# A change to a kernel

A Trainium2 kernel in Tile. Each change is traced through the code before it is run; then its result is given, and at the end why.

## The inputs

From the reference program:

~~~python
D_MODEL = 1024
BATCH = 1
SEQ = 512
DEPTH = 2
CHUNK = 64
N_META = 16
N_HEADS_A = 8
HEAD_DIM = 64
D_A = N_HEADS_A * HEAD_DIM
N_IDX_HEADS = 8
IDX_DIM = HEAD_DIM
TOPK_MAX = 256
POOL_WINDOWS = (2, 4, 8, 16)
N_POOL_GROUPS = len(POOL_WINDOWS)
D_B = D_MODEL // 2
POOL_GROUP_DIM = D_B // N_POOL_GROUPS
Q_BLOCK = 128
ROPE_THETA = 10000.0
EPS = 1e-6
NEG_INF = -1e30
IN_WIDTHS = (D_A, HEAD_DIM, HEAD_DIM, D_A, D_B, D_B, N_IDX_HEADS * IDX_DIM, IDX_DIM, N_IDX_HEADS, 2 * D_MODEL)
D_IN = sum(IN_WIDTHS)
kernel_name = 'hybrid_dsa_pool_gated_block'
_drawn_inputs = setup_inputs
def setup_inputs(seed: int = 0) -> dict:
    key = jax.random.key(seed)
    ks = jax.random.split(key, 12)
    def nrm(k, shape, scale):
        return scale * jax.random.normal(k, shape, jnp.float32)
    return {
        'x': nrm(ks[0], (BATCH, SEQ, D_MODEL), 1.0),
        'meta_tokens': nrm(ks[1], (N_META, D_MODEL), 1.0),
        'norm_gain': 1.0 + nrm(ks[2], (DEPTH, D_MODEL), 0.05),
        'w_in': nrm(ks[3], (DEPTH, D_MODEL, D_IN), D_MODEL ** -0.5),
        'q_norm_gain': 1.0 + nrm(ks[4], (DEPTH, HEAD_DIM), 0.05),
        'k_norm_gain': 1.0 + nrm(ks[5], (DEPTH, HEAD_DIM), 0.05),
        'pool_w': nrm(ks[6], (DEPTH, N_POOL_GROUPS, POOL_GROUP_DIM, POOL_GROUP_DIM), POOL_GROUP_DIM ** -0.5),
        'pool_b': nrm(ks[7], (DEPTH, D_B), 0.02),
        'pool_scale': 1.0 + nrm(ks[8], (DEPTH, D_B), 0.1),
        'w_branch_a': nrm(ks[9], (DEPTH, D_A, D_MODEL), D_A ** -0.5),
        'w_branch_b': nrm(ks[10], (DEPTH, D_B, D_MODEL), D_B ** -0.5),
        'w_out': nrm(ks[11], (DEPTH, D_MODEL, D_MODEL), D_MODEL ** -0.5),
    }
def setup_inputs(seed=0):
    import zlib
    import numpy as np
    out = dict(_drawn_inputs(seed))
    spreads = {}
    factors = {'q_norm_gain': 8.0, 'k_norm_gain': 8.0, 'pool_b': 6.016}
    for name, (base, spread) in spreads.items():
        noise = np.random.default_rng([zlib.crc32(name.encode()), seed]).standard_normal(out[name].shape)
        drawn = base * np.exp(spread * noise) if base else spread * noise
        out[name] = jnp.asarray(drawn.astype(out[name].dtype))
    for name, factor in factors.items():
        out[name] = (out[name] * factor).astype(out[name].dtype)
    return out
~~~

## The kernel

This version passes the check below. Parts that the changes do not touch are left out, as marked.

~~~python
from collections import deque
from contextlib import ExitStack, nullcontext
import concourse.bass as bass
import concourse.tile as tile
from concourse import mybir
from concourse._compat import with_exitstack
F32 = mybir.dt.float32
F32R = mybir.dt.float32r
AF = mybir.ActivationFunctionType
OP = mybir.AluOpType
AX = mybir.AxisListType
D = 1024
KT = D // 128
T = 528
NM = 16
NH = 8
HD = 64
EPS = 1e-6
BIG = 1e30
TAKEN = -3e38
IDX_SCALE = (NH ** -0.5) * (HD ** -0.5)
TOK = [(0, 16), (16, 128), (144, 128), (272, 128), (400, 128)]
HB = 272
NCOL = 968
LB = 6
PB = 4
R_ATT = (1.95, 1.7)
FULL = 1.0
# ... lines 29 to 35 stand in the diff
QN = 2
R_IDX = 3
UF = 2
QI = 3
LEAD = 5
NK = [144, 272, 400, 528]
KPARTS = [[(0, 144)], [(0, 272)], [(0, 400)], [(0, 272), (272, 256)]]
KV = 200
class Metered:
    def __init__(self, engine, cost):
        self.engine, self.cost, self.us = engine, cost, 0.0
    def __getattr__(self, name):
# ... lines 48 to 70 left out
def tile_block(ctx: ExitStack, tc: tile.TileContext, x, meta, w_in, pool_w, w_a, w_b, w_out, rows, hgain, c_tab, out):
    nc = tc.nc
    act, gp = nc.scalar, nc.gpsimd
    pe, dve = Metered(nc.tensor, pe_cost), Metered(nc.vector, dve_cost)
    one = ctx.enter_context(tc.tile_pool(name="one", bufs=1))
    wpool = ctx.enter_context(tc.tile_pool(name="wpool", bufs=2))
    tmp = ctx.enter_context(tc.tile_pool(name="tmp", bufs=2))
# ... lines 78 to 82 left out
    def bank(tag, dt=F32):
        return psum.tile([128, 512], dt, tag=tag, name=tag, bufs=BANKS[tag])
# ... lines 85 to 89 left out
    for l in range(2):
        wi = w_rows(w_in[l], 0, w_in.shape[2])
        keep |= {len(chunks), len(chunks) + 2}
        chunks.append([(wi[:, :, 2176:2432], 0)])
        plain.add(len(chunks))
        chunks.append([(wi[:, :, 512:640], 0), (wi[:, :, 2688:2816], 128)])
        mb = [3784, 4040, 4296, 4552]
        order = [2432, 1664, 1920, 1408, 1152, 0, 640, 896, 256]
        chunks += [[(wi[:, :, c:c + 256], 0)] for c in order]
# ... lines 99 to 104 left out
    W = {"load": 0, "prep": 0, "use": 0}
    raws, ready = {}, {}
    def w_place():
        c = W["load"]
        W["load"] += 1
        kt = chunks[c][0][0].shape[1]
        raws[c] = [wpool.tile([128, kt // 2, 2048 // kt], F32, tag="raw", name="raw", bufs=4) for s in range(2)]
        return c
    def w_fetch(c, s):
        kt = chunks[c][0][0].shape[1]
        for src, o in chunks[c]:
            nc.sync.dma_start(raws[c][s][:, :, o:o + src.shape[2]], src[:, s * kt // 2:(s + 1) * kt // 2, :])
    def w_load():
        if W["load"] < len(chunks):
            c = w_place()
            for s in range(2):
                w_fetch(c, s)
# ... lines 122 to 129 left out
        return wpool.tile([128, 1024], F32R, tag="w", name="w", bufs=8)
    def w_prep_enqueue(casts_first=False, after=None):
        c = W["prep"]
        if c >= len(chunks):
            return
        W["prep"] += 1
# ... lines 136 to 149 left out
        def high(s):
            his[s] = split(0)
            act.copy(his[s], raws[c][s])
        def low(s):
            dve.tensor_sub(split(1), raws[c][s], f(his[s]))
# ... lines 155 to 157 left out
        def second():
# ... lines 159 to 181 left out
        else:
            prep_q.extend((lambda: high(0), second, lambda: low(1)))
    def mixed_prep(c):
        r0, r1 = raws[c]
        blk = {"a11": r0[:, :, 0:128], "a21": r0[:, :, 128:256], "a12": r1[:, :, 0:128], "a22": r1[:, :, 128:256]}
        src = {"a11": "a11", "a12": "a12", "a22": "a22", "s3": "a11", "s2": "s2", "s1": "a21", "s4": "a12"}
        ops = ready[c]
        def hi(n):
            t = w_tile().rearrange("p (s k e) -> p s k e", s=2, k=4)
            ops[n] = t
            act.copy(t[:, 0], blk[src[n]])
        def lo(n):
            dve.tensor_sub(ops[n][:, 1], blk[src[n]], f(ops[n][:, 0]))
# ... lines 195 to 202 left out
        def i2():
# ... lines 204 to 207 left out
            mix(dve, "a21", "a21", "a22", OP.add)
# ... lines 209 to 223 left out
        def i8():
            lo("a22")
            del raws[c]
            w_load()
# ... lines 228 to 237 left out
    def chunk(ahead=True):
        flush_prep()
        c = W["use"]
        W["use"] += 1
        if ahead:
            w_prep_enqueue()
        return ready.pop(c)
# ... lines 245 to 248 left out
    def later(fn, n=2):
        pend.append((count[0] + n, fn))
# ... lines 251 to 266 left out
    def group_done():
        count[0] += 1
        due = [p for p in pend if p[0] <= count[0]]
        for p in due:
            pend.remove(p)
        for p in due:
            p[1]()
        if prep_q and hold[0]:
            hold[0] -= 1
            prep_one()
        half_done()
        spare[0] += FULL * (pe.us - seen[0]) - (dve.us - seen[1])
        spare[0] = min(spare[0], CAP)
        seen[0], seen[1] = pe.us, dve.us
        while spare[0] > 0 and sel:
            before = dve.us
            try:
                next(sel[0])
            except StopIteration:
                sel.popleft()
            spare[0] -= dve.us - before
        seen[1] = dve.us
    def flush():
        while pend:
            pend.popleft()[1]()
    def drain():
        while fill:
            pump()
    consts = one.tile([128, NCOL], F32, name="consts")
    par = one.tile([32, 128], F32, name="par")
    start = one.tile([128, 2, D], F32, tag="D", name="start")
    junk, mt = start[:, 0, :], start[:16, 1, :]
    dma = nc.sync.dma_start
# ... lines 300 to 308 stand in the diff
                      c_tab[64:, 328:].rearrange("p (s t d) -> p s t d", s=2, t=5)[:, :, 1, :])
# ... lines 310 to 317 stand in the diff
    dve.tensor_copy(idle[:, :256], f(idle[:, :256]))
    def spin(n):
        ps = bank("d")
# ... lines 321 to 339 stand in the diff
    hmask = consts[:, 320:328]
    ctab = consts[:, 328:648].rearrange("p (t d) -> p t d", t=5)
    stab = consts[:, 648:968].rearrange("p (t d) -> p t d", t=5)
# ... lines 343 to 349 stand in the diff
    dram = ctx.enter_context(tc.tile_pool(name="dram", bufs=1, space=bass.MemoryType.DRAM))
    KK = one.tile([128, 2, T], F32R, name="KK")
    KI = {}
    V = one.tile([128, 4, 64], F32, name="V")
    VM = one.tile([16, 64], F32, name="VM")
    wab = one.tile([128, 3, NH], F32, name="wab")
    wsg = one.tile([128, 3, NH], F32, name="wsg")
    Cg = one.tile([128, 5, 64], F32, name="Cg")
    Sg = one.tile([128, 5, 64], F32, name="Sg")
    BV = one.tile([128, 4, 2, 64], F32, name="BV")
    RQ = one.tile([128, 4, NH], F32, name="RQ")
    qm = one.tile([128, NH, 16], F32R, name="qm")
    NR = one.tile([128, 4, NH], F32, name="NR")
    def small(n, name):
        return tmp.tile([128, n], F32, tag=f"sm{n}", name=name, bufs=6)
    def sheet(n, name):
        if n > HB:
            return tmp.tile([128, 544], F32, tag="L", name=name, bufs=LB)
        return tmp.tile([128, HB], F32, tag="tt", name=name, bufs=6)
    def tables(l, keys):
        if keys:
            gk = tmp.tile([128, 64], F32, tag="gk", name="gk", bufs=1)
            gp.tensor_scalar(gk, gains[:, 1, l], -0.125, None, op0=OP.mult)
        g = gk if keys else gains[:, 0, l]
        def bc(g):
            return g[:, None, :].to_broadcast([128, 5, 64])
        def sw(g):
            return g.rearrange("p (a d) -> p a d", a=2)[:, None, ::-1, :].to_broadcast([128, 5, 2, 32])
        s4 = stab.rearrange("p t (a d) -> p t a d", a=2)
        gp.tensor_tensor(Cg, ctab, bc(g), op=OP.mult)
        gp.tensor_tensor(Sg.rearrange("p t (a d) -> p t a d", a=2), s4, sw(g), op=OP.mult)
    def inv_rms(o, i, eng=gp):
        half = mhalf[:o.shape[0], :1].to_broadcast(list(o.shape))
        if i is not None:
            eng.tensor_scalar(o, i, EPS, None, op0=OP.add)
        return gp.tensor_tensor(o, o, half, op=OP.pow).ins
    hhi = one.tile([128, KT, T], F32R, name="hhi")
    hlo = one.tile([128, KT, T], F32R, name="hlo")
    H = hhi, hlo
    NF = [None]
    NM = []
    def norm_cols(l, rstd, tiles):
        a, b = TOK[tiles[0]][0], sum(TOK[tiles[-1]])
        rb = bank("a")
        for t in tiles:
            s, m = TOK[t]
            pe.transpose(rb[:, s - a:s - a + m], rstd[:m, t:t + 1].to_broadcast([m, 128]), ident[:m, :m])
        if a == 0:
            NF[0] = [one.tile([128, 4, T], F32, tag=tag, name="nf") for tag in ("Ahi", "Alo")]
        def column(k):
            dve.scalar_tensor_tensor(NF[0][k // 4][:, k % 4, a:b], RES[0][:, k, a:b],
                                     parT[:, l * 8 + k:l * 8 + k + 1], rb[:, :b - a], op0=OP.mult, op1=OP.mult)
        return column
    def norm_half(l, hf, rstd, lag=1, pool=(1, 3, 5, 7), done=False):
        a, n = (0, HB) if hf == 0 else (HB, T - HB)
        column = (lambda k: None) if done else norm_cols(l, rstd, (0, 1, 2) if hf == 0 else (3, 4))
        nf = [NF[0][k // 4][:, k % 4, a:a + n] for k in range(KT)]
        for k in range(KT + lag):
            if k < KT:
                column(k)
                end = act.copy(hhi[:, k, a:a + n], nf[k])
            if k >= lag:
                j = k - lag
                (gp if j in pool else dve).tensor_sub(hlo[:, j, a:a + n], nf[j], f(hhi[:, j, a:a + n]))
        return end.ins
    def by_columns(ps, n, passes):
        for p, (h, w) in enumerate(passes):
            for k in range(KT):
                j = slice(32 * (k % 4), 32 * (k % 4) + 32)
                pe.matmul(ps[j, :n], h(k), w(k), start=p == 0 and k < 4, stop=p == len(passes) - 1 and k >= 4,
                          skip_group_check=True)
    def meta_sum(ps, n, then):
        part = tmp.tile([128, HB], F32, tag="tt", name="part", bufs=6)
        act.copy(part[:, :n], ps[:, :n])
        def add():
            total = bank("a")
            pe.matmul(total[:16, :n], fold[:, :16], part[:, :n], start=True, stop=True)
            then(total)
        later(add, 1)
    def meta_queries(g, raw):
        ps = bank("d")
        by_columns(ps, 256, [(lambda k: NM[k // 4][:, k % 4, :], lambda k: raw[k // 4][:, k % 4, :])])
        dst = qm[:, 4 * g:4 * g + 4, :]
        later(lambda: meta_sum(ps, 256, lambda total: q_post(0, total, True, dst, g)), 1)
    def tok_group(t, w):
        e = 256
        s, m = TOK[t]
        ps = bank("d")
        for h in H:
            for k in range(KT):
                pe.matmul(ps[:m, :e], h[:, k, s:s + m], w[0][k][:, :e], start=k == 0 and h is hhi, stop=False)
                if h is hlo and k == 3:
                    half_done()
        for k in range(KT):
            pe.matmul(ps[:m, :e], hhi[:, k, s:s + m], w[1][k][:, :e], start=False, stop=k == KT - 1)
        return ps
    def plain_mm(ps, t, k, raw):
        s, m = TOK[t]
        pe.matmul(ps[:m, :KV], NF[0][k // 4][:, k % 4, s:s + m], raw[k // 4][:, k % 4, :KV], start=k == 0,
# ... lines 449 to 456 stand in the diff
        return pss
    def plain_group(t, raw):
        ps = bank("d")
        for k in range(KT):
            plain_mm(ps, t, k, raw)
            if k == 3:
                half_done()
        return ps
    def dense(w, mt_, a, n, rhs=H, kt=KT, late=False):
        ps = bank("d")
        c = slice(mt_ * 128, (mt_ + 1) * 128)
        steps = [(w[0], r, k) for k in range(kt) for r in rhs] + [(w[1], rhs[0], k) for k in range(kt)]
        if late:
            steps.sort(key=lambda e: e[2] == kt - 1 if late == "k" else e[1] is rhs[1])
        parts = max(n * kt // 1024, 1)
        for e, (ww, r, k) in enumerate(steps):
            pe.matmul(ps[:, :n], ww[k][:, c], r[:, k, a:a + n], start=e == 0, stop=e == len(steps) - 1)
            if (e + 1) % (len(steps) // parts) == 0 and e + 1 < len(steps):
                (group_done if (e + 1) * 4 // len(steps) == 2 and parts == 4 else half_done)()
        return ps
    def swapped(ap, h):
        return ap.rearrange("p (h a d) -> p h a d", h=h, a=2)[:, :, ::-1, :]
    def kv_post(l, t, ps):
        s, m = TOK[t]
        p2 = ps[:m, :256].rearrange("p (g c) -> p g c", g=2)[:, :, 0:64]
# ... lines 482 to 490 stand in the diff
        for g, (C, S) in enumerate(((Cg, Sg), (ctab, stab))):
            dve.tensor_tensor(v1[:, g], p2[:, g], C[:m, t], op=OP.mult)
            dve.tensor_tensor(t2[:m, 64 * g:64 * g + 64].rearrange("p (a d) -> p a d", a=2),
# ... lines 494 to 508 stand in the diff
                for h in range(NH):
                    dve.tensor_scalar(BV[:, h // 2, h % 2, :], rp[:, :64], hmask[:, h:h + 1], None, op0=OP.mult)
            later(meta_values, 3)
        gp.tensor_tensor(t1[:m, :128], t1[:m, :128], t2[:m, :128], op=OP.add)
        ks = tmp.tile([128, 4, 128], F32R, tag="P", name="ks", bufs=PB)
# ... lines 514 to 520 stand in the diff
        def trans():
            tp = bank("a", F32R)
            for j in range(4):
                pe.transpose(tp[:, j * 128:j * 128 + m], ks[:m, j, :], identr[:m, :m])
# ... lines 525 to 532 stand in the diff
        p3 = ps[:m, :256].rearrange("p (h d) -> p h d", h=4)
        t1 = tmp.tile([128, HB], F32, tag="tt", name="t1", bufs=6)
        t2 = tmp.tile([128, HB], F32, tag="tt", name="t2", bufs=6)
        v1 = t1[:m, :256].rearrange("p (h d) -> p h d", h=4)
        C, S = (Cg[:m, t], Sg[:m, t]) if normed else (ctab[:m, t], stab[:m, t])
        dve.tensor_tensor(v1, p3, C[:, None, :].to_broadcast([m, 4, 64]), op=OP.mult)
        dve.tensor_tensor(t2[:m, :256].rearrange("p (h a d) -> p h a d", h=4, a=2), swapped(ps[:m, :256], 4),
                          S.rearrange("p (a d) -> p a d", a=2)[:, None, :, :].to_broadcast([m, 4, 2, 32]), op=OP.mult)
        if normed:
            sq = tmp.tile([128, HB], F32, tag="tt", name="sq", bufs=6)
            act.activation(sq[:m, :256], ps[:m, :256], AF.Square, scale=HD ** -0.5)
            ss = small(4, "ss4")
            rq = small(4, "rq")
        def norms():
            dve.tensor_reduce(ss[:m], sq[:m, :256].rearrange("p (h d) -> p h d", h=4), axis=AX.X, op=OP.add)
            inv_rms(rq[:m] if t == 0 else RQ[:, t - 1, 4 * g:4 * g + 4], ss[:m], dve)
        if normed and t == 0:
            norms()
        gp.tensor_tensor(t1[:m, :256], t1[:m, :256], t2[:m, :256], op=OP.add)
# ... lines 552 to 555 left out
        def second():
            if normed and t == 0:
                dve.tensor_tensor(v1, v1, rq[:m, :, None].to_broadcast([m, 4, 64]), op=OP.mult)
            act.copy(qs[:m, :, 0:64], v1)
            if normed and t:
                norms()
        def third():
            dve.tensor_sub(qs[:m, :, 64:128], v1, f(qs[:m, :, 0:64]))
        def trans():
            tp = bank("a", F32R)
            for h in range(4):
                pe.transpose(tp[:, h * 128:h * 128 + m], qs[:m, h, :], identr[:m, :m])
            act.copy(dst, f(tp).rearrange("p (h c) -> p h c", h=4)[:, :, :m])
        later(second, 1)
        later(third, QN if normed else QI)
        later(trans, QN + 1 if normed else QI + 1)
    SC = {}
    def index_steps(i, g, qS):
        n = NK[i]
        for hh in range(4):
            h = 4 * g + hh
            r = tmp.tile([128, 544], F32, tag="L", name="r", bufs=LB)
            for o, w in KPARTS[i]:
                ps = bank("a")
# ... lines 580 to 582 left out
                act.activation(r[:, o:o + e], ps[:, :e], AF.Relu, scale=wab[:, i - 1, h:h + 1])
            later(lambda h=h, r=r: accumulate(i, h, r), 1)
            yield
    def accumulate(i, h, r):
        n = NK[i]
        if h == 0:
            SC[i] = tmp.tile([128, n], F32, tag=f"sc{i}", name=f"sc{i}", bufs=1)
            dve.tensor_scalar(SC[i], r[:, :n], wsg[:, i - 1, 0:1], 0.0, op0=OP.mult, op1=OP.add)
        else:
            dve.scalar_tensor_tensor(SC[i], r[:, :n], wsg[:, i - 1, h:h + 1], SC[i], op0=OP.mult, op1=OP.add)
        if h == NH - 1:
            dve.memset(SC[i][0:64, n - 64:n], -BIG)
            if i % 2:
                sel.append(topk_steps([i - 1, i]))
    X0 = {name: one.tile([128, n], F32, name=f"late_{name}") for name, n in (("w", NH), ("abs", 4), ("sign", 4))}
    def late_weights():
        wp = bank("a")
        w4 = X0["w"].rearrange("p (g a b) -> p a g b", g=2, a=2)
        for a in range(2):
            pe.matmul(wp[64 * a:64 * a + 64, :4].rearrange("p (g b) -> p g b", g=2), ident[:, 64:128], w4[:, a],
                      start=True, stop=True)
        act.activation(X0["abs"], wp[:, :4], AF.Abs, scale=IDX_SCALE)
        act.activation(X0["sign"], wp[:, :4], AF.Sign, scale=-1.0)
    def late_queries(g, raw, now):
        ps = bank("d")
        for k in range(KT):
            for a in range(2):
                pe.matmul(ps[64 * a:64 * a + 64, :128], NF[0][k // 4][:, k % 4, 80:144],
                          raw[k // 4][:, k % 4, 128 * a:128 * a + 128], start=k == 0, stop=k == KT - 1,
                          skip_group_check=True)
        def post():
            p3 = ps[:, :128].rearrange("p (h d) -> p h d", h=2)
            t1 = tmp.tile([128, HB], F32, tag="tt", name="t1", bufs=6)
            t2 = tmp.tile([128, HB], F32, tag="tt", name="t2", bufs=6)
            v1 = t1[:, :128].rearrange("p (h d) -> p h d", h=2)
            dve.tensor_tensor(v1, p3, ctab0[:, None, :].to_broadcast([128, 2, 64]), op=OP.mult)
            dve.tensor_tensor(t2[:, :128].rearrange("p (h a d) -> p h a d", h=2, a=2), swapped(ps[:, :128], 2),
                              stab0.rearrange("p (a d) -> p a d", a=2)[:, None, :, :].to_broadcast([128, 2, 2, 32]),
                              op=OP.mult)
            gp.tensor_tensor(t1[:, :128], t1[:, :128], t2[:, :128], op=OP.add)
            qs = tmp.tile([128, 2, 128], F32R, tag="P", name="qs", bufs=PB)
            dst = tmp.tile([128, 2, 128], F32R, tag="B", name="q0", bufs=8)
            def trans():
                tp = bank("a", F32R)
                for b in range(2):
                    pe.transpose(tp[:, b * 128:b * 128 + 128], qs[:, b, :], identr)
                act.copy(dst, f(tp)[:, :256].rearrange("p (h c) -> p h c", h=2))
            later(lambda: act.copy(qs[:, :, 0:64], v1), 1)
            later(lambda: dve.tensor_sub(qs[:, :, 64:128], v1, f(qs[:, :, 0:64])), QI)
            later(trans, QI + 1)
            later(lambda: fill.append(late_scores(g, dst)), FI - 1)
        if now:
            post()
        else:
            later(post, 1)
    def late_scores(g, q):
        n = NK[0]
        for b in range(2):
            r = tmp.tile([128, 544], F32, tag="L", name="r", bufs=LB)
            ps = bank("a")
# ... lines 643 to 645 left out
            act.activation(r[:, n - 1::-1], ps[:, :n], AF.Relu, scale=X0["abs"][:, e:e + 1])
            later(lambda e=e, r=r: late_sum(e, r), 1)
# ... lines 648 to 659 left out
        ps = bank("a")
# ... lines 661 to 684 left out
    def attention(ensure):
# ... lines 686 to 690 left out
                pms[i] = tmp.tile([128, NH, 16], F32, tag="pm", name="pm")
# ... lines 692 to 701 left out
        def soft(u):
# ... lines 703 to 706 left out
            for hh, pi, o, w, ps in st[u]:
# ... lines 708 to 710 left out
                dve.tensor_tensor_reduce(L[hh][:, o:o + e], ps[:, :e], SC[i][:, n - 1::-1] if i == 0 else SC[i][:, o:o + e], 1.0,
                                         3e38 if pi == 0 else mn[:, hh:hh + 1], op0=OP.add, op1=OP.min,
                                         accum_out=mn[:, hh:hh + 1])
            dve.tensor_tensor(mn, mn, RQ[:, i, 2 * j:2 * j + 2], op=OP.mult)
            for hh in range(2):
                h = 2 * j + hh
                act.activation(L[hh][:, :n], L[hh][:, :n], AF.Exp, scale=NR[:, i, h:h + 1], bias=mn[:, hh:hh + 1],
                               accum_out=sm[:, hh:hh + 1])
            st[u] = L, sm
        def scale(u):
# ... lines 721 to 729 left out
        def turn(u):
# ... lines 731 to 733 left out
            for b0 in range(1, i + 2, 2):
                bs = [b for b in (b0, b0 + 1) if b <= i + 1]
                tp = bank("a")
# ... lines 737 to 753 left out
        def meta_turn(i):
            tp = bank("a")
# ... lines 756 to 791 left out
    def meta_attn(qm):
        ps = bank("a")
# ... lines 794 to 806 left out
        tp = bank("a")
# ... lines 808 to 819 left out
    def sums_of_h(l, s0, n2):
        ts_ = one.tile([128, 2, 2, 4, T // 2], F32R, tag="R", name="hsum")
# ... lines 822 to 825 left out
        def sums(g):
# ... lines 827 to 831 left out
            dma(far[:, 0, g], a0)
            act.copy(ts_[:, 1, 0, k, :n2], a1)
            act.copy(ts_[:, 0, 0, k, :n2], b1)
        def lows(g):
            k = slice(2 * g, 2 * g + 2)
            a1, b0, b1 = nf[0][:, k, c1], nf[1][:, k, c0], nf[1][:, k, c1]
            dve.tensor_tensor(b0, b0, b1, op=OP.subtract)
            dma(far[:, 1, g], b0)
            dve.tensor_sub(ts_[:, 1, 1, k, :n2], a1, f(ts_[:, 1, 0, k, :n2]))
            dve.tensor_sub(ts_[:, 0, 1, k, :n2], b1, f(ts_[:, 0, 0, k, :n2]))
        back = {}
        def fetch(w, g):
            if (w, g) == (0, 1):
                back[w, g] = [(slice(k, k + 1), sheet(n2, "hsheet")[:, None, :n2]) for k in (2, 3)]
            else:
                t = tmp.tile([128, T], F32, tag="B", name="hsheet", bufs=8) if w == 0 else sheet(T, "hsheet")
                back[w, g] = [(slice(2 * g, 2 * g + 2), t[:, :2 * n2].rearrange("p (k c) -> p k c", k=2))]
            for k, t in back[w, g]:
                dma(t, far[:, w, g, k.start - 2 * g:k.stop - 2 * g])
        def high(w, g):
            if w == 0 and not t1_:
                t1_.append(one.tile([128, 2, 4, T // 2], F32R, tag="Alo", name="hsum1"))
            for k, t in back[w, g]:
                act.copy(H[0][:, k, c1] if w else t1_[0][:, 0, k, :n2], t)
# ... lines 856 to 867 left out
        operands = {
# ... lines 869 to 872 left out
            "s2": lambda s, k: ts_[:, 0, s, k, :n2],
            "s3": lambda s, k: ts_[:, 1, s, k, :n2],
# ... lines 875 to 877 left out
    ROLES = [(0, 1, 2), (2, 0, 1), (1, 2, 0)]
    NEEDS = {"a11": 1, "a12": 2, "s2": 4, "s1": 5, "s3": 6, "s4": 7, "a22": 8}
    def mix_gates(zb, ta, s0, n2, operands, splits, alos):
        base = popped[0] - progress[W["use"]]
        for q in range(8):
            c = W["use"]
            W["use"] += 1
            ops = ready[c]
            w_prep_enqueue()
            bs = [bank("d") for _ in range(3)]
            U, S, X = (bs[r] for r in ROLES[q % 3])
# ... lines 889 to 897 left out
            def end():
                done[0] += 1
                group_done()
                while prep_q and (popped[0] < base + 9 * q + LEAD + done[0] * 9 // 7 or (q == 7 and done[0] > 4)):
                    prep_one()
            def gate(eh, t, src, in_sheet):
                j = 2 * q + eh
                cs = slice(s0 + t * n2, s0 + (t + 1) * n2)
                if q < 4:
                    th = src if in_sheet else sheet(n2, "th")[:, :n2]
                    act.activation(th, src, AF.Tanh, scale=0.5)
                    d = zb[:, j, cs]
                    later(lambda: dve.scalar_tensor_tensor(d, th, 1.0, d, op0=OP.add, op1=OP.mult), 2)
                else:
                    act.activation(ta[j - KT][:, cs], src, AF.Tanh, scale=0.5)
            def total(eh, t, ps, part):
                o = sheet(n2, "c")[:, :n2]
                dve.tensor_tensor(o, ps[:, :n2], part, op=OP.add)
                gate(eh, t, o, True)
            def out(ps, name):
                o = sheet(n2, name)[:, :n2]
                act.copy(o, ps[:, :n2])
                return o
            if q >= 4:
                for j in (2 * q - KT, 2 * q + 1 - KT):
                    ta[j] = tmp.tile([128, T], F32, tag="B", name="ta", bufs=8)
# ... lines 924 to 926 left out
            product(X, "a12", True)
# ... lines 928 to 930 left out
            total(0, 0, X, p1)
            end()
            product(S, "s1", True)
            p5 = out(S, "p5")
            end()
            if q == 7:
                alos()
            product(U, "s3", False)
            total(1, 1, U, p5)
            end()
            product(S, "s4", False)
            end()
            product(U, "a22", False)
            total(0, 1, S, u)
            gate(1, 0, U[:, :n2], False)
# ... lines 946 to 1002 stand in the diff
    for l in range(2):
        full = [(0, 0, HB, 0), (1, HB, T - HB, 0)]
        halves = full if l == 0 else [(1, 16, T - 16, 0)]
        KI[0] = one.tile([128, 2, T], F32R, tag="C", name="KI")
        kept = dram.tile([128, KT, T], F32, name="kept0") if l == 0 else rows_kept
        def turn_rows(k):
            t = room[0][:, k % 4]
            dve.transpose(t, RES[0][:, k, 16:])
            rows_ = rows_kept.rearrange("(b i) f -> i b f", i=32)
            def leave():
                for a in range(4):
                    dma(rows_[:, :, k * 128 + 32 * a:k * 128 + 32 * a + 32],
                        t[32 * a:32 * a + 32].rearrange("p (b j) -> p b j", j=32))
            later(leave, 1)
        rate[0] = R_IDX
        def index_queries(t, g, w):
            qi = tmp.tile([128, 4, 128], F32R, tag="B", name="qi", bufs=8)
            ps = tok_group(t, w)
# ... lines 1021 to 1034 stand in the diff
        group_done()
        turns = deque(range(4, KT))
# ... lines 1037 to 1046 stand in the diff
            else:
                index_queries(t, 0, w)
            if l and t > 2:
                turn_rows(turns.popleft())
            group_done()
            if (what, t) == ("k", 4):
                del raws[kv]
                w_load()
                w_prep_enqueue(True, halved)
        w = chunk()
        for t in range(1, 5):
            if t == 1:
                late_chunk(1, early_raw + 2)
            else:
                index_queries(t, 1, w)
            for k in (2 * t - 2, 2 * t - 1) if l == 0 else ():
                dma(kept[:, k, :], RES[0][:, k, :])
            group_done()
        s0, n2 = (0, T // 2) if l == 0 else (16, (T - 16) // 2)
        early, late, last_sum, operands = sums_of_h(l, s0, n2)
        def queries(g):
            w = chunk()
            for t in range(1, 5):
                dst = QS[t - 1, g] = tmp.tile([128, 4, 128], F32R, tag="B", name="qq", bufs=8)
                ps = tok_group(t, w)
                later(lambda t=t, ps=ps, dst=dst: q_post(t, ps, True, dst, g), 1)
                group_done()
        tables(l, False)
        sb = one.tile([128, 4, T], F32, tag="D", name="silb")
        for c in range(2):
            w = chunk()
            for mi in range(2):
                j = 2 * c + mi
                for hf, a, n, o in halves:
                    ps = dense(w, mi, a, n)
                    th = sheet(n, "th")
                    act.activation(th[:, :n], ps[:, :n], AF.Tanh, scale=0.5)
                    later(lambda th=th, ps=ps, j=j, a=a, n=n: dve.scalar_tensor_tensor(
                        sb[:, j, a:a + n], th[:, :n], 1.0, ps[:, :n], op0=OP.add, op1=OP.mult), 1)
                    group_done()
                    if hf and early:
# ... lines 1088 to 1090 left out
        mhi = one.tile([128, 4, T], F32R, tag="Ahi", name="mhi")
        mlo = one.tile([128, 4, T], F32R, tag="Alo", name="mlo")
        def finish(j, u, cur):
            dve.scalar_tensor_tensor(cur[:, 16:544], cur[:, 16:544], 1.0 / (2 << j), u[:, 16:544], op0=OP.mult,
                                     op1=OP.subtract)
        def mix(j, u, pj, l=l, pw=pw, sb=sb, mhi=mhi, mlo=mlo, halves=halves):
            b = parT[:, 16 + 4 * l + j:17 + 4 * l + j]
            s = psc[:, 4 * l + j:4 * l + j + 1]
            pss = []
            for hf, a, n, o in halves:
                ps = bank("a")
                pe.matmul(ps[:, :n], pw[:, j, :], pj[:, 16 + a:16 + a + n], start=True, stop=True)
                pss.append(ps)
            def second():
                for (hf, a, n, o), ps in zip(halves, pss):
                    d = sb[:, j, a:a + n]
                    dve.scalar_tensor_tensor(d, ps[:, :n], b, d, op0=OP.add, op1=OP.mult)
                    act.activation(mhi[:, j, a:a + n], d, AF.Copy, scale=s)
            def third():
                for hf, a, n, o in halves:
                    dve.scalar_tensor_tensor(mlo[:, j, a:a + n], sb[:, j, a:a + n], s, f(mhi[:, j, a:a + n]),
                                             op0=OP.mult, op1=OP.subtract)
            later(second, 1)
            later(third, 2)
        drain()
        for c in (1, 0):
            w = chunk()
            for mi in (1, 0):
                j = 2 * c + mi
                u = tmp.tile([128, 544], F32, tag="L", name="u", bufs=LB)
                gp.memset(u[:, 0:16], 0.0)
                for hf, a, n, o in full:
                    ps = dense(w, mi, a, n)
                    act.copy(u[:, 16 + a:16 + a + n], ps[:, :n])
                    group_done()
                cur, other = u, None
                for e in range(j + 1):
# ... lines 1128 to 1130 left out
                    gp.tensor_tensor(nxt[:, lo_:544], cur[:, lo_:544], cur[:, lo_ - d:544 - d], op=OP.add)
                    other = cur if cur is not u else None
                    cur = nxt
                gp.tensor_tensor(cur[:, 16:32], cur[:, 16:32], rect[:, j, :], op=OP.mult)
                later(lambda j=j, u=u, cur=cur: finish(j, u, cur), UF + j // 2)
                later(lambda j=j, u=u, cur=cur: mix(j, u, cur), UF + 1 + j // 2)
        zb = one.tile([128, KT, T], F32, tag="C", name="zb")
        ta = {}
        queries(0)
        sa = one.tile([128, 4, T], F32, tag="D", name="sila")
        SIL["a"] = sa
        for c in range(2):
            w = chunk()
            for mi in range(2):
                j = 2 * c + mi
                for hf, a, n, o in halves:
                    ps = dense(w, mi, a, n)
                    th = sheet(n, "th")
                    act.activation(th[:, :n], ps[:, :n], AF.Tanh, scale=0.5)
                    later(lambda th=th, ps=ps, j=j, a=a, n=n: dve.scalar_tensor_tensor(
                        sa[:, j, a:a + n], th[:, :n], 1.0, ps[:, :n], op0=OP.add, op1=OP.mult), 1)
                    group_done()
# ... lines 1153 to 1163 left out
        fill.append(attend())
# ... lines 1165 to 1199 left out
        for c in range(2):
            w = chunk()
            for mi in range(4):
# ... lines 1203 to 1215 left out
                if c == 0:
                    if mi == 0:
                        RES[0] = one.tile([128, KT, T] if l == 0 else [128, 4, D], F32, tag="R", name="res")
# ... lines 1219 to 1223 left out
        if l == 0:
# ... lines 1225 to 1237 left out
                        t = tmp.tile([128, HB], F32, tag="tt", name="tq", bufs=6)
# ... lines 1239 to 1241 left out
                        t = last[hf] = tmp.tile([128, HB], F32, tag="tt", name="tl", bufs=6)
# ... lines 1243 to 1256 left out
            room[0] = one.tile([128, 4, 512], F32, tag="D", name="turned")
# ... lines 1258 to 1274 left out
            hooks = {0: lambda: stats(1), 1: lambda: norm_half(1, 1, mm, KT)}
# ... lines 1276 to 1288 left out
                    ot = tmp.tile([128, HB], F32, tag="tt", name="ot", bufs=6)
# ... lines 1290 to 1293 left out
_OUT = (1, 512, 1024)
# ... lines 1295 to 1317 left out
def kernel(**inputs):
# ... lines 1319 to 1324 left out
    rows = [np.asarray(inputs[n]).reshape(-1, 128) for n in ('norm_gain', 'pool_b', 'pool_scale')]
    heads = [np.asarray(inputs[n]).reshape(-1) for n in ('q_norm_gain', 'k_norm_gain')]
    given += [("rows", np.concatenate(rows)), ("head_gains", np.concatenate(heads)), ("tables", _tables())]
    for name, a in given:
        arrays[f"in_{name}_dram"] = a
        args.append(nc.dram_tensor(f"in_{name}_dram", a.shape, mybir.dt.from_np(a.dtype), kind="ExternalInput").ap())
    args.append(nc.dram_tensor("out_0_dram", _OUT, F32, kind="ExternalOutput").ap())
# ... lines 1332 to 1335 left out
~~~

## The check

Each version is built for the chip and then run in the instruction-level simulator with its race detector on. The run must end, and the outputs must be finite and agree with the reference within bounds. A version can fail by a data race, a semaphore race, a deadlock, NaN or inf, wrong values, a read of memory that it has not written, or a refusal by the build. The simulator fills memory that was never written with NaN and refuses most reads of bytes that still belong to an earlier tile. Tile gives a tile its slot at its first write; tiles of one tag take their slots in the order in which the code first writes them, while other ready work may be reordered; a deadlock over slots is found when the kernel is built.

## Change 1, to the kernel above

~~~diff
--- before.py
+++ after.py
@@ -29,7 +29,6 @@
 CAP = 1.5
 W0 = 16
 W1 = 4
-W2 = 3
 LAG0 = 2
 LAG2 = 3
 FI = 6
@@ -300,9 +299,8 @@
     xt = one.tile([128, 4, D], F32, tag="C", name="xt")
     dma(consts[:, :128], c_tab[:, :128])
     dma(xt[:, 0, :], x[0, 0:128, :])
-    dma(xt[:, 1, :], x[0, 128:256, :])
+    act.dma_start(par, rows)
     act.dma_start(mt, meta)
-    act.dma_start(par, rows)
     late_tab = one.tile([128, 2, 64], F32, name="late_tab")
     for a in range(2):
         act.dma_start(late_tab[64 * a:64 * a + 64],
@@ -310,8 +308,6 @@
     warm = one.tile([128, 1], F32, name="warm")
     ones = one.tile([128, 1], F32, name="ones")
     dve.memset(ones, 1.0)
-    mhalf = one.tile([128, 1], F32, name="mhalf")
-    dve.memset(mhalf, -0.5)
     act.activation(warm, ones, AF.Exp)
     idle = tmp.tile([128, 544], F32R, tag="L", name="idle", bufs=LB)
     dve.memset(f(idle[:, :256]), 0.0)
@@ -321,19 +317,16 @@
         for _ in range(n):
             pe.matmul(ps[:, :256], idle[:, :128], idle[:, :256], start=True, stop=True)
     spin(W0)
-    roused = one.tile([128, 1], F32, name="roused")
-    gp.tensor_scalar(roused, ones, EPS, None, op0=OP.add)
-    gp.tensor_tensor(roused, roused, mhalf, op=OP.pow)
     gains = one.tile([128, 2, 2, 64], F32, name="gains")
     first, kv = w_place(), w_place()
-    w_fetch(kv, 0)
-    w_fetch(kv, 1)
+    for s in range(2):
+        w_fetch(kv, s)
+    for t in range(1, 4):
+        dma(xt[:, t, :], x[0, t * 128:(t + 1) * 128, :])
     dma(consts[:, 128:], c_tab[:, 128:])
     dma(gains, bass.AP(tensor=hgain.tensor, offset=hgain.offset, ap=[[0, 128], [128, 2], [64, 2], [1, 64]]))
     for s in range(2):
         w_fetch(first, s)
-    for t in range(2, 4):
-        dma(xt[:, t, :], x[0, t * 128:(t + 1) * 128, :])
     ident = consts[:, 0:128]
     rect = consts[:, 128:192].rearrange("p (g c) -> p g c", g=4)
     repl = consts[:16, 192:320]
@@ -343,7 +336,12 @@
     ctab0, stab0 = late_tab[:, 0], late_tab[:, 1]
     identr = one.tile([128, 128], F32R, name="identr")
     act.copy(identr, ident)
+    mhalf = one.tile([128, 1], F32, name="mhalf")
+    dve.memset(mhalf, -0.5)
     parT = one.tile([128, 32], F32, name="parT")
+    rowed = one.tile([128, 6, 5], F32, name="rowed")
+    RR = rowed[:, 0:2, :].rearrange("p a t -> p t a")
+    ss0, e0, hr, ir = (rowed[:, i] for i in range(2, 6))
     fold = one.tile([128, 32], F32, name="fold")
     psc = one.tile([128, 8], F32, name="psc")
     RES = [one.tile([128, KT, T], F32, tag="R", name="res")]
@@ -449,8 +447,8 @@
                   stop=k == KT - 1)
     def plain_trio(raw, mid):
         pss = [bank("v"), bank("d"), bank("d")]
-        for t in (1, 2):
-            for k in range(KT):
+        for k in range(KT):
+            for t in (1, 2):
                 plain_mm(pss[t], t, k, raw)
         mid()
         by_columns(pss[0], KV, [(lambda k: NF[0][k // 4][:, k % 4, 0:32], lambda k: raw[k // 4][:, k % 4, :KV])])
@@ -482,9 +480,14 @@
         sq = tmp.tile([128, 64], F32, tag="tt", name="sq", bufs=6)
         ss = small(1, "ss")
         act.activation(sq[:m], ps[:m, 0:64], AF.Square, scale=HD ** -0.5, accum_out=ss[:m])
-        rk = small(1, "rk")
-        with tc.issue_after(first_root[0]) if l == 0 else nullcontext():
+        if l == 0:
+            act.activation(ss[:m], ss[:m], AF.Relu, bias=e0[:m, t:t + 1])
+            gp.tensor_tensor(RR[:m, t, 0:1], ss[:m], mhalf[:m], op=OP.pow)
+            half, raised, plain_ = hr[:m, t:t + 1], ir[:m, t:t + 1], RR[:m, t, 1:2]
+        else:
+            rk = small(1, "rk")
             inv_rms(rk[:m], ss[:m])
+            half, raised, plain_ = 0.5, IDX_SCALE, 1.0
         t1 = tmp.tile([128, HB], F32, tag="tt", name="t1", bufs=6)
         t2 = tmp.tile([128, HB], F32, tag="tt", name="t2", bufs=6)
         v1 = t1[:m, :128].rearrange("p (g d) -> p g d", g=2)
@@ -494,15 +497,15 @@
                               p2[:, g].rearrange("p (a d) -> p a d", a=2)[:, ::-1, :],
                               S[:m, t].rearrange("p (a d) -> p a d", a=2), op=OP.mult)
         if t:
-            act.activation(V[:, t - 1, :], ps[:, 64:128], AF.Copy, scale=0.5)
+            act.activation(V[:, t - 1, :], ps[:, 64:128], AF.Copy, scale=half)
             if t == 1:
-                act.copy(X0["w"], ps[:, 192:200])
-                later(late_weights, 3)
+                act.activation(X0["w"], ps[:, 192:200], AF.Copy, scale=plain_)
+                later(late_weights, 1)
             else:
-                act.activation(wab[:, t - 2], ps[:, 192:200], AF.Abs, scale=IDX_SCALE)
+                act.activation(wab[:, t - 2], ps[:, 192:200], AF.Abs, scale=raised)
                 act.activation(wsg[:, t - 2], ps[:, 192:200], AF.Sign)
         else:
-            act.activation(VM, ps[:m, 64:128], AF.Copy, scale=0.5)
+            act.activation(VM, ps[:m, 64:128], AF.Copy, scale=half)
             def meta_values():
                 rp = bank("a")
                 pe.matmul(rp[:, :64], repl, VM, start=True, stop=True)
@@ -514,7 +517,10 @@
         k4 = ks[:m].rearrange("p (g a) (b d) -> p g a b d", g=2, b=2)
         b1 = v1[:, :, None, :].to_broadcast([m, 2, 2, 64])
         def second():
-            dve.tensor_scalar(t1[:m, :64], t1[:m, :64], rk[:m], None, op0=OP.mult)
+            if l == 0:
+                dve.tensor_tensor(v1, v1, RR[:m, t, :, None].to_broadcast([m, 2, 64]), op=OP.mult)
+            else:
+                dve.tensor_scalar(t1[:m, :64], t1[:m, :64], rk[:m], None, op0=OP.mult)
             act.copy(k4[:, :, 0], b1)
         def third():
             dve.tensor_sub(k4[:, :, 1], b1, f(k4[:, :, 0]))
@@ -525,8 +531,8 @@
             t4 = f(tp).rearrange("p (g j c) -> p g j c", g=2, j=2)
             act.copy(KK[:, :, s:s + m], t4[:, 0, :, :m])
             act.copy(KI[0][:, :, s:s + m], t4[:, 1, :, :m])
-        later(second, 1)
-        later(third, 2)
+        later(second, 1 if l else 2)
+        later(third, 2 if l else 3)
         later(trans, 4)
     def q_post(t, ps, normed, dst, g=0):
         s, m = TOK[t]
@@ -946,57 +952,80 @@
             end()
             splits()
             ready.pop(c)
-    ss0 = one.tile([128, 5], F32, name="ss0")
-    rstd = one.tile([128, 5], F32, name="rstd0")
     dve.memset(ss0, 1.0)
-    first_root = [None]
-    def x_half(hf, after=None):
-        a, n = (0, HB) if hf == 0 else (HB, T - HB)
-        ts_ = (0, 1, 2) if hf == 0 else (3, 4)
-        raised = None
-        for t in ts_:
-            s, m = TOK[t]
-            src = mt if t == 0 else xt[:, t - 1, :]
-            if t == 2:
-                dve.tensor_tensor_reduce(RES[0].rearrange("p k t -> p (k t)")[:, :D], src, src, 1.0 / D, 0.0,
-                                         op0=OP.mult, op1=OP.add, accum_out=ss0[:m, t:t + 1])
-            else:
-                with tc.issue_after(after) if after else nullcontext():
-                    squared = act.activation(junk[:m], src, AF.Square, scale=D ** -0.5, accum_out=ss0[:m, t:t + 1]).ins
-        for c in (slice(0, 2), slice(2, 3)) if hf == 0 else (slice(3, 5),):
-            with tc.issue_after(raised) if raised else nullcontext():
-                raised = inv_rms(rstd[:, c], ss0[:, c])
-        first_root[0] = raised
-        for t in (1, 0, 2) if hf == 0 else ts_:
-            s, m = TOK[t]
-            src = mt if t == 0 else xt[:, t - 1, :]
-            kk = KT if t == 0 else 4
-            for k0 in range(0, KT, kk):
-                tp = bank("v" if t == 0 else "a")
-                for k in range(kk):
-                    c = (k0 + k) * 128
-                    pe.transpose(tp[:, k * m:(k + 1) * m], src[:, c:c + 128], ident[:m, :m])
-                with tc.issue_after(squared):
-                    (act.copy if (t, k0) in ((1, 4), (2, 0), (2, 4), (3, 4), (4, 4)) else dve.tensor_copy)(
-                        RES[0][:, k0:k0 + kk, s:s + m], tp[:, :kk * m].rearrange("p (k c) -> p k c", k=kk))
-    x_half(0)
-    tp = bank("d")
-    pe.transpose(tp[:, :32], par, ident[:32, :32])
-    dve.tensor_copy(parT, tp[:, :32])
-    spin(W1)
-    first_tile = norm_cols(0, rstd, (0, 1))
-    spin(W2)
-    second_tile = norm_cols(0, rstd, (2,))
-    for column in (first_tile, second_tile):
+    def x_rows(t):
+        return mt if t == 0 else xt[:, t - 1, :]
+    def x_turn(t):
+        s, m = TOK[t]
+        kk = KT if t == 0 else 4
+        for k0 in range(0, KT, kk):
+            tp = bank("v" if t == 0 else "a")
+            for k in range(kk):
+                c = (k0 + k) * 128
+                pe.transpose(tp[:, k * m:(k + 1) * m], x_rows(t)[:, c:c + 128], ident[:m, :m])
+            (act.copy if k0 else dve.tensor_copy)(
+                RES[0][:, k0:k0 + kk, s:s + m], tp[:, :kk * m].rearrange("p (k c) -> p k c", k=kk))
+    def x_roots(tiles):
+        for t in tiles:
+            m = TOK[t][1]
+            act.activation(junk[:m], x_rows(t), AF.Square, scale=D ** -0.5, accum_out=ss0[:m, t:t + 1])
+        c = slice(tiles[0], tiles[-1] + 1)
+        inv_rms(RR[:, c, 1], ss0[:, c])
+        gp.tensor_scalar(e0[:, c], ss0[:, c], EPS, EPS * EPS, op0=OP.mult, op1=OP.add)
+    def row_scales(tiles):
+        c = slice(tiles[0], tiles[-1] + 1)
+        dve.tensor_scalar(hr[:, c], RR[:, c, 1], 0.5, None, op0=OP.mult)
+        dve.tensor_scalar(ir[:, c], RR[:, c, 1], IDX_SCALE, None, op0=OP.mult)
+    def gained(s):
+        w = raws[kv][s][:, :, :KV]
+        dve.tensor_tensor(w, w, parT[:, 4 * s:4 * s + 4, None].to_broadcast([128, 4, KV]), op=OP.mult)
+    def x_mm(ps, t, ks):
+        s, m = TOK[t]
+        for k in ks:
+            pe.matmul(ps[:m, :KV], RES[0][:, k, s:s + m], raws[kv][k // 4][:, k % 4, :KV], start=k == 0,
+                      stop=k == KT - 1)
+    def first_keys():
+        tp = bank("d")
+        pe.transpose(tp[:, :32], par, ident[:32, :32])
+        dve.tensor_copy(parT, tp[:, :32])
+        x_roots((0, 1))
+        x_turn(1)
+        gained(0)
+        x_turn(0)
+        spin(W1)
+        pss = [None, bank("d"), bank("d")]
+        x_mm(pss[1], 1, range(4))
+        gained(1)
+        column = norm_cols(0, RR[:, :, 1], (0, 1))
         for k in range(KT):
             column(k)
-    halved = norm_half(0, 0, rstd, KT, (), True)
-    for b in range(2):
-        NM.append(tmp.tile([128, 4, 32], F32, tag="pm", name="nm"))
-        act.copy(NM[b], NF[0][b][:, :, 0:32])
-    dve.tensor_scalar(psc, parT[:, 24:32], 0.5, None, op0=OP.mult)
-    dve.tensor_reduce(fold, ident.rearrange("p (j c) -> p c j", j=4), axis=AX.X, op=OP.add)
-    tables(0, True)
+        x_mm(pss[1], 1, range(4, KT))
+        x_roots((2,))
+        x_turn(2)
+        dve.tensor_scalar(psc, parT[:, 24:32], 0.5, None, op0=OP.mult)
+        dve.tensor_reduce(fold, ident.rearrange("p (j c) -> p c j", j=4), axis=AX.X, op=OP.add)
+        pss[0] = bank("v")
+        by_columns(pss[0], KV, [(lambda k: RES[0][:, k, 0:32], lambda k: raws[kv][k // 4][:, k % 4, :KV])])
+        column = norm_cols(0, RR[:, :, 1], (2,))
+        for k in range(4):
+            column(k)
+        x_turn(3)
+        for k in range(4, KT):
+            column(k)
+        x_roots((3, 4))
+        tables(0, True)
+        x_mm(pss[2], 2, range(KT))
+        row_scales((0, 1, 2))
+        halved = norm_half(0, 0, None, KT, (1, 3, 5, 7), True)
+        for b in range(2):
+            NM.append(tmp.tile([128, 4, 32], F32, tag="pm", name="nm"))
+            act.copy(NM[b], NF[0][b][:, :, 0:32])
+        x_turn(4)
+        return pss, halved
+    def x_group(t):
+        ps = bank("d")
+        x_mm(ps, t, range(KT))
+        later(lambda: kv_post(0, t, ps), 1)
     hooks = {0: lambda: None}
     rows_kept = dram.tile([T - 16, D], F32, name="kept1")
     room = [None]
@@ -1021,14 +1050,13 @@
             later(lambda: q_post(t, ps, False, qi), 1)
             later(lambda: fill.append(index_steps(t - 1, g, qi)), FI)
         kv = W["use"] + 1
-        pss = plain_trio(raws[kv], hooks[0])
+        early_raw = W["use"]
         if l == 0:
-            w_prep_enqueue(True)
-        early_raw = W["use"]
-        w = chunk()
-        W["use"] += 1
-        if l == 0:
-            x_half(1, halved)
+            pss, halved = first_keys()
+        else:
+            pss = plain_trio(raws[kv], hooks[0])
+            w = chunk()
+            W["use"] += 1
         for t in (1, 2):
             later(lambda t=t, ps=pss[t]: kv_post(l, t, ps), 1)
         later(lambda ps=pss[0]: meta_sum(ps, KV, lambda total: kv_post(l, 0, total)), 1)
@@ -1037,10 +1065,33 @@
         def late_chunk(g, c, now=False):
             late_queries(g, raws.pop(c), now)
             w_load()
-        late_chunk(0, early_raw, True)
-        halved = norm_half(0, 1, rstd, KT) if l == 0 else hooks[1]()
-        group_done()
-        for what, t in (("q", 2), ("k", 3), ("k", 4), ("q", 3), ("q", 4)):
+        if l == 0:
+            x_group(3)
+            group_done()
+            w_prep_enqueue(True)
+            w = chunk()
+            W["use"] += 1
+            column = norm_cols(0, RR[:, :, 1], (3, 4))
+            row_scales((3, 4))
+            x_group(4)
+            group_done()
+            for k in range(KT):
+                column(k)
+            late_chunk(0, early_raw, True)
+            del raws[kv]
+            w_load()
+            halved = norm_half(0, 1, None, KT, (1, 3, 5, 7), True)
+            group_done()
+            index_queries(2, 0, w)
+            group_done()
+            w_prep_enqueue(True, halved)
+            order = ("q", 3), ("q", 4)
+        else:
+            late_chunk(0, early_raw, True)
+            halved = hooks[1]()
+            group_done()
+            order = ("q", 2), ("k", 3), ("k", 4), ("q", 3), ("q", 4)
+        for what, t in order:
             if what == "k":
                 ps = plain_group(t, raws[kv])
                 later(lambda t=t, ps=ps: kv_post(l, t, ps), 1)
~~~

### Trace

1. The diff in order.
   - Constant `W2` goes.
   - DMA order: `par` now precedes `mt` on the ACT queue. The `xt` rows 1 to 3 move behind the `kv` fetches.
   - The early `mhalf` and the `roused` warm-up go. `mhalf` returns after `identr`.
   - New tile `rowed` [128, 6, 5] F32 is cut into `RR` (rows 0, 1), `ss0` (2), `e0` (3), `hr` (4) and `ir` (5).
   - `plain_trio` swaps its two loops.
   - `kv_post` in layer 0 uses `e0`, `RR`, `hr` and `ir`, and `second` and `third` run one group later there.
   - `x_half` gives way to `x_turn`, `x_roots`, `row_scales`, `gained`, `x_mm`, `first_keys` and `x_group` (tags "v", "a", "d").
   - The layer loop takes a new branch at l == 0.

2. DMA order and removed names. `par` is read by `pe.transpose(tp[:, :32], par, ident[:32, :32])` in `first_keys`, after `act.dma_start(par, rows)`; Tile orders the read after the DMA. `mt` and each `xt` row are also written before their traced readers. `roused`, `first_root`, `rstd` and `x_half` are not read by any printed added line. `mhalf` is read only by `inv_rms` and `kv_post`, both called after its `dve.memset(mhalf, -0.5)`. This closes.

3. Is the algebra of the unnormalised keys sound? `gained(s)` multiplies `raws[kv][s][:, :, :200]` by `parT[:, 4s:4s+4]`, which are the layer-0 gains for k = 4s..4s+3. `x_mm` then gives y, with the true projection r·y. `e0 = EPS*ss0 + EPS*EPS` equals EPS·(ss0+EPS) = EPS/r². So `(ss + e0)^-0.5 · y` equals the normed key. The index key needs r, which is `RR[:, t, 1]`. V needs r/2, which is `hr`; |w| needs r·IDX_SCALE, which is `ir`; the sign needs neither, as r > 0. The formulas hold if every scale is filled.

4. Operand rules. `act.activation(ss, ss, AF.Relu, bias=e0[:m, t:t+1])` takes a [P,1] bias, which the Trainium skill's ScalarE page allows. `scale=half` as a [P,1] operand is allowed by the same page. Among the GpSimd operands are `ss`, `mhalf`, `RR`, `ss0` and `e0`, all in SBUF. `gained` has both inputs in SBUF and starts at partition 0. No operand is refused on the printed lines.

5. PSUM tags in `first_keys`. Tag "d": the `par` transpose tile is read by the copy to `parT`, the `spin(W1)` bank follows, then `pss[1]` is first written by `x_mm(pss[1], 1, range(4))`, and `pss[2]` by `x_mm(pss[2], 2, ...)`. Tag "v": `x_turn(0)` writes 8·16 = 128 columns and is copied out before `pss[0]` is written. Tag "a": `rb` of `norm_cols(..., (2,))` is held across `x_turn(3)`, whose two tiles are each copied out. The BANKS counts are left out, so no total can be formed. Nothing printed shows a cycle.

6. Who fills the columns of `rowed` before each read? `dve.memset(ss0, 1.0)` fills only row 2. `x_roots((0, 1))`, `x_roots((2,))` and `x_roots((3, 4))` write `RR[:, c, 1]` and `e0[:, c]`, so rows 1 and 3 are full by the end of `first_keys`. `RR[:m, t, 0:1]` is written in `kv_post` itself before `second` reads it. Rows 4 and 5 are written only by `row_scales`: `first_keys` calls `row_scales((0, 1, 2))`, so `hr[:, 0:3]` and `ir[:, 0:3]` are set there. The loop body later calls `row_scales((3, 4))`. Does any `kv_post` for t = 3 come before it?

7. Following the counts. `later` does `pend.append((count[0] + n, fn))`. `group_done` first does `count[0] += 1`, then runs each entry with `p[0] <= count[0]`. Let count be C after `first_keys`. The loop appends `kv_post` for t = 1 and t = 2 and `meta_sum` with due C+1. Then:
   - `x_group(3)` issues its eight matmuls and appends `kv_post(0, 3, ps)` with due C+1.
   - `group_done()` raises count to C+1 and runs all four entries, `kv_post(0, 3, ps)` among them.
   - Only afterwards come `w_prep_enqueue(True)`, `chunk()`, `norm_cols(...)` and `row_scales((3, 4))`.

8. What that `kv_post` reads at t = 3. `half, raised, plain_ = hr[:m, t:t + 1], ir[:m, t:t + 1], RR[:m, t, 1:2]` selects `hr[:, 3:4]` and `ir[:, 3:4]`. The reads are not deferred: `act.activation(V[:, t - 1, :], ps[:, 64:128], AF.Copy, scale=half)` and `act.activation(wab[:, t - 2], ps[:, 192:200], AF.Abs, scale=raised)` are traced directly in the body, not in `second` or `third`. Tile tracks dependencies in traced order, so the later `row_scales((3, 4))` is a writer after these readers; it must wait for them and cannot feed them.

9. Could those bytes hold a value anyway? `rowed` is one tile in `one` with its own default tag, and `hr` is row 4, touched nowhere else in the printed lines. The earlier slices `c = slice(0, 3)` stop before column 3. So column 3 of rows 4 and 5 is unwritten, NaN in the simulator. The activations that write V block 2 (`V[:, 2, :]`) and `wab[:, 1]` read it.

10. The other tiles by the same count. t = 1 and t = 2 read columns 1 and 2, filled in `first_keys`. The t = 0 entry runs from `meta_sum`, one group later, with column 0 filled. t = 4 is issued by `x_group(4)` after `row_scales((3, 4))`, so column 4 is filled. Only tile 3 is caught.

11. The remaining layer-0 lines. `raws[kv]` is deleted after `x_group(4)`, its last reader; the final loop with `order = ("q", 3), ("q", 4)` never reaches the `("k", 4)` deletion again. `late_chunk(0, early_raw, True)` reads `NF` columns 80..143, written by the columns of tiles (0, 1). `late_weights` at lag 1 reads `X0["w"]`, written in `kv_post(1)` just before. These close.

12. Weighing. The read of `hr[:, 3:4]` and `ir[:, 3:4]` before any write is certain on every schedule, since the traced order fixes it. The forecast is a failure by a read of never-written memory.

Verdict before the run: it reads memory that it has not written, or goes out of bounds (chance of passing: 5 in 100).

### Result

The version deadlocked.

~~~text
DeadlockException: Deadlock detected!
Tile raw_673 (needed by I-675, InstDMACopy from kernel.py::115) is waiting for a slot of tag 'raw' (without tag= or offset=, a tile's tag is its name) of pool 'wpool' (bufs=4); all of that tag's slots are held by raw_464, raw_465, raw_468, raw_469.
Tile t2_458 (needed by I-460, InstTensorTensor from kernel.py::50) is waiting for a slot of tag 'tt' of pool 'tmp' (bufs=6); all of that tag's slots are held by t1_316, t1_331, t1_365, t1_379, t1_421, t1_457.
If the tiles on a line above must be live at the same time, raise bufs= for their tag or give some of them another tag.
  line 1383, in kernel: with tile.TileContext(nc) as tc:
~~~

## Trying a fix

`t2_458` is the second `tt` tile of `post` in `late_chunk(0, early_raw, True)`. The six holders are the `t1` of `kv_post` for tiles 1, 2, 0, 3 and 4, then `post`'s own `t1_457`. Counting the retained `group_done()` before `turns`, those posts run at groups 1, 1, 2, 2 and 3. With `third` now three groups later, the first release is group 4, traced behind this immediate `post` on DVE. `raw_673` likely waits for preparation behind that stall. The post must follow group 4's releases; deferring it keeps the new key lags. Separately, steps 7 and 8 stand despite the missed group: tile 3 reads `hr` and `ir` before `row_scales((3, 4))`; one five-tile fill in `first_keys` mends that.

~~~diff
--- before.py
+++ after.py
@@ -1016,5 +1016,5 @@
         tables(0, True)
         x_mm(pss[2], 2, range(KT))
-        row_scales((0, 1, 2))
+        row_scales((0, 1, 2, 3, 4))
         halved = norm_half(0, 0, None, KT, (1, 3, 5, 7), True)
         for b in range(2):
@@ -1073,10 +1073,9 @@
             W["use"] += 1
             column = norm_cols(0, RR[:, :, 1], (3, 4))
-            row_scales((3, 4))
             x_group(4)
             group_done()
             for k in range(KT):
                 column(k)
-            late_chunk(0, early_raw, True)
+            late_chunk(0, early_raw)
             del raws[kv]
             w_load()
~~~

At group 4 the `third` calls of tiles 1 and 2 precede `post`, so three key tiles plus its two make five of six `tt` slots. The `P` writes at group 5 follow two transposes, so four buffers should suffice. All five scale columns are filled after `x_roots((3, 4))`. The late bank "d" stays live only until group 4, before the next query group. Left-out preparation code and PSUM counts remain the main risks, but passing is likelier than not. Chance of passing: 77 in 100.

The patched version passed the check.

The pass confirms that the deferred `post` lets the `tt` slots turn over; it was not run on a chip. The patch cures the fault for the check and gives up the immediate post. "must follow group 4's releases" is too strong: shorter lags would release tiles 1 and 2 at group 3. No run tested either hunk alone, but the `row_scales` hunk touches no `tt` tile. Its single slice makes tiles 0 to 2 wait for the roots of 3 and 4; a separate `row_scales((3, 4))` before `x_group(3)` would avoid that. The `raw` remark guessed at left-out lines.

## Why change 1 failed

A tile waits at its first write while all slots of its tag are held, so a release has to be reachable without passing that write; the message names the six holders. Before the change, `late_chunk` came right after group 1, when only the `t1` of tiles 1 and 2 and the `part` of `meta_sum` were live; the post's two tiles made five of six. Which edge keeps the scheduler from moving the releases ahead is not named.

On a chip. The build stops while the instructions are being ordered, so no program exists and nothing reaches a chip.

The trace in hindsight. No step counted tag 'tt'. Step 1 noted that "`second` and `third` run one group later there", but step 5 took up only PSUM tags. Step 7 missed the `group_done()` before `turns = deque(range(4, KT))`: `kv_post(0, 3, ps)` runs at C+2, not C+1 with the other three. Nor did it ask how many `t1` tiles the entries leave live. Step 11 passed `late_chunk(0, early_raw, True)` on its `NF` columns alone, though `bufs=6`, the lags and the immediate `post()` were printed.

Apart from step 7's group number, steps 6 to 9 hold as a second fault: `kv_post` for tile 3 is traced before `row_scales((3, 4))`. The patched version lacks it, since `first_keys` now fills all five columns. The simulator's answer to that fault alone was not run. Step 12 ranked it first, though a slot deadlock is found at build. Step 1's remark on the `xt` rows fits row 1 only: rows 2 and 3 stood behind the `kv` fetches already.

To carry over. When a change lengthens the lag of deferred work or puts more of it ahead of a helper called immediately, count at each group the live tiles of every shared tag, the helper's own included, against its `bufs`; where they exceed it, ask whether a release can come without passing the waiting write.
